# A change to a kernel

A Trainium2 kernel in Tile. Each change is traced through the code before it is run; then its result is given, and at the end why.

## The inputs

From the reference program:

~~~python
D_MODEL = 1024
BATCH = 1
SEQ = 256
DEPTH = 1
HEAD_DIM = 64
ATTN_HEADS = 8
ATTN_WIDTH = ATTN_HEADS * HEAD_DIM
ROPE_DIM = HEAD_DIM // 4
ROPE_THETA = 500000.0
DILATED_PATTERNS = ((128, 1), (512, 4), (2048, 16))
HG_HEADS = 4
HG_EXPAND = 128
HG_VDIM = 128
HG_KDIM = HG_HEADS * HG_EXPAND
HG_WIDTH = HG_HEADS * HG_VDIM
HG_CHUNK = 64
MIX_WIDTH = ATTN_WIDTH + HG_WIDTH
IN_SIZES = (ATTN_WIDTH, ATTN_WIDTH, ATTN_WIDTH, HG_KDIM, HG_KDIM, HG_WIDTH, HG_WIDTH)
IN_COLS = sum(IN_SIZES)
D_FF = 2816
EPS = 1e-6
NEG_INF = -1e30
DEPTH_2 = 2
CHUNK = 64
D_A = D_MODEL // 2
S5_H = 16
S5_G = D_A // S5_H
S5_P = 64
DT_MIN = 1e-3
DT_MAX = 1e-1
D_B = D_MODEL - D_A
POOL_WINDOWS = (2, 4, 8, 16)
POOL_GROUPS = len(POOL_WINDOWS)
POOL_C = D_B // POOL_GROUPS
SB_HEADS = 16
SB_HEAD_DIM = D_MODEL // SB_HEADS
SB_BLOCK = 128
N_EXPERTS = 16
N_EXPERT_GROUPS = 4
EXPERTS_PER_GROUP = N_EXPERTS // N_EXPERT_GROUPS
TOP_K = 2
D_EXPERT = 512
PLE_DIM = 256
LN_EPS = 1e-5
F32 = jnp.float32
def setup_inputs(seed=0):
    out = dict(first_inputs(seed))
    for name, value in second_inputs(seed + 1).items():
        if name != "x":
            out[name + "_2"] = value
    return out
def setup_inputs(seed=0):
    import zlib
    import numpy as np
    out = dict(_drawn_inputs(seed))
    spreads = {}
    factors = {'q_norm': 3.985,
     'k_norm': 4.227,
     's5_lambda_re_2': 64.0,
     's5_b_re_2': 3.438,
     'ffn2_norm': 3.438,
     's5_b_im_2': 6.584,
     's5_c_re_2': 2.778,
     's5_c_im_2': 3.234,
     'ln_ffn_g_2': 2.814,
     'ln_ffn_b_2': 2.954}
    for name, (base, spread) in spreads.items():
        noise = np.random.default_rng([zlib.crc32(name.encode()), seed]).standard_normal(out[name].shape)
        drawn = base * np.exp(spread * noise) if base else spread * noise
        out[name] = jnp.asarray(drawn.astype(out[name].dtype))
    for name, factor in factors.items():
        out[name] = (out[name] * factor).astype(out[name].dtype)
    return out
~~~

## The kernel

This version passes the check below. Parts that the changes do not touch are left out, as marked.

~~~python
from contextlib import ExitStack
import concourse.bass as bass
import concourse.tile as tile
from concourse import mybir
from concourse._compat import with_exitstack
F32 = mybir.dt.float32
F32R = mybir.dt.float32r
BF = mybir.dt.bfloat16
I32 = mybir.dt.int32
AF = mybir.ActivationFunctionType
OP = mybir.AluOpType
AX = mybir.AxisListType
P = 128
D = 1024
T = 256
DFF = 2816
NE = 16
DE = 512
CAP = 64
ALPHA = 4.0 ** 0.25
NEG = -1e30
C_ROPE, C_POOL, C_IOTA = 0, 32, 96
O_UNEG, O_LT, O_HG, O_LOW, O_CNT = 0, 128, 256, 384, 400
NCST, NONCE = 160, 784
V_HGO, V_PSC, V_LB0, V_LB1, V_D, V_LRE, V_LIM, V_LDT = 0, 1, 5, 9, 13, 17, 33, 49
V_G = 65
NVEC = 153
G_FFN1, G_MIX, G_FFN2 = 8, 9, 10
RING, RING3, H3 = 11, 13, 6
SPLIT = 832
PLE = (0, 0, 0, 2, 5, 8)
S5 = ("U0 U0 O0 U1 O0 O1 U1 O1 O2 V0 O2 V0 W0 W1 O3 V1 O3 V1 W2 W3 Y0 Y0 Y1 Y1 p0 p1 Y2 Y2 P4 Y3 Y3 G0 G1 "
      "P5 G2 G3 p2 p3 P6 L0 L1 L2 L3 P7 P0 P1")
MIX = ("q0 q0 q0 q0 q0 q1 q1 q1 q1 q1 A0 A1 A0 v0 A0 A1 v0 v0 v0 h0 A1 A0 h0 A0 h0 A1 A1 h0 f0 f0 A2 f0 "
       "f0 A2 d0 i0 A3 A2 A3 i0 A2 A2 A3 A3 A3 i0 i0 r0 g0 r0 r0 r0 g0 r0 g0 r0 g0 r0 P0 g0 P1 g0 P2 P3 "
       "P4 P5")
STICK = ("V0 V0 V0 V0 Q0 Q0 Q0 Q0 A0 Q1 Q1 A0 A1 Q1 A0 Q1 A1 A0 A1 A2 Q2 Q2 A1 A2 Q2 A3 A3 A2 Q2 A3 A2 A3 "
         "A4 V1 A5 V1 A4 V1 A4 V1 A5 A4 Q3 Q3 A5 Q3 Q3 A6 A5 P0 A7 P1 A6 P2 A6 P3 A7 A6 P4 A7 A7 P5")
@with_exitstack
def transformer_kernel(ctx: ExitStack, tc: tile.TileContext, A, out, stop=None):
    nc = tc.nc
    PE, V, S, G = nc.tensor, nc.vector, nc.scalar, nc.gpsimd
    cpool = ctx.enter_context(tc.tile_pool(name="cst", bufs=1))
    hpool = ctx.enter_context(tc.tile_pool(name="h", bufs=8))
    rpool = ctx.enter_context(tc.tile_pool(name="r", bufs=RING))
    xpool = ctx.enter_context(tc.tile_pool(name="x", bufs=4))
    qpool = ctx.enter_context(tc.tile_pool(name="q", bufs=9))
    mpool = ctx.enter_context(tc.tile_pool(name="m", bufs=1))
    spool = ctx.enter_context(tc.tile_pool(name="s", bufs=7))
    psum = ctx.enter_context(tc.tile_pool(name="ps", bufs=4, space=bass.MemoryType.PSUM))
    pacc = ctx.enter_context(tc.tile_pool(name="pa", bufs=4, space=bass.MemoryType.PSUM))
    def tl(pool, tag, cols, shape, dt, name, bufs=None):
        n = 1
        for s in shape:
            n *= s
        assert n <= cols, (name, shape)
        t = pool.tile([P, cols], dt, tag=tag, name=name, bufs=bufs)
        t = t[:, :n]
        if len(shape) == 2:
            t = t.rearrange("p (a b) -> p a b", b=shape[1])
        elif len(shape) == 3:
            t = t.rearrange("p (a b c) -> p a b c", b=shape[1], c=shape[2])
        elif len(shape) == 4:
            t = t.rearrange("p (a b c d) -> p a b c d", b=shape[1], c=shape[2], d=shape[3])
        return t
    cur = {}
    def H(shape, dt=F32, name="h"):
        return tl(hpool, "h", 1024, shape, dt, name)
    def M(shape, dt=F32, name="m", wide=None):
        if wide is None and cur["both"]:
            cur["m_n"] = (cur.get("m_n", -1) + 1) % (H3 + RING3)
            wide = cur["m_n"] >= H3
        if wide:
            return tl(mpool, "r3", 1024, shape, dt, name, RING3)
        return tl(mpool, "m", 1024, shape, dt, name, H3)
    cur["both"] = True
    def X(shape, dt=F32, name="x"):
        return tl(xpool, "x", 1024, shape, dt, name)
    def XH(shape, dt=F32, name="xh"):
        return tl(xpool, "xh", 1024, shape, dt, name)
    def Q(shape, dt=F32, name="q"):
        return tl(qpool, "q", 512, shape, dt, name)
    def SM(shape, dt=F32, name="s"):
        return tl(spool, "s", 64, shape, dt, name)
    def PT(shape, name="pt"):
        return tl(psum, "t", 512, shape, F32, name)
    def PA(shape, name="pa"):
        return tl(pacc, "a", 512, shape, F32, name)
    LEAD_FIRST = [G,V,V,G]
    LEAD_MIX, LEAD_FFN, LEAD_S5, LEAD_STICK = [G, V, V, V], [G, V, V, V], [G, G, G, G], [G,G]
    LEND = [X, XH] * 4 + [H] * 4
    def fb(ap):
        return ap.bitcast(F32)
    first = XH([P], name="first")
    vec = cpool.tile([P, NVEC], F32, name="vec")
    cst = cpool.tile([P, NCST], F32, name="cst")
    xt = [H([D], name=f"x{i}") for i in range(2)]
    grow = X([D], name="rows")
    one = XH([P], name="one")[:1, :]
    V.memset(one, 1.0)
    nc.sync.dma_start(xt[0], A["x"][:P, :])
    S.dma_start(grow[:1, :], A["ln"][G_FFN1:G_FFN1 + 1, :])
    nc.sync.dma_start(xt[1], A["x"][P:, :])
    S.dma_start(first, A["first"][:, :P])
    S.dma_start(vec, A["first"][:, P:])
# ... lines 106 to 110 left out
    cm05 = cpool.tile([P, 4], F32, name="cm05")
    G.memset(cm05, -0.5)
    qkn = cpool.tile([P, 144], F32, name="qkn")
    hgm = cpool.tile([P, P], mybir.dt.uint8, name="hgm")
    low = cpool.tile([P, 16], mybir.dt.uint8, name="low")
    identr = cpool.tile([P, P], F32R, name="identr")
    ident = fb(identr)
    G.tensor_copy(identr, first)
    mone = cpool.tile([P, 1], F32R, name="mone")
    uneg = cpool.tile([P, P], F32R, name="uneg")
    oneb = cpool.tile([P, 1], BF, name="oneb")
    ltb = cpool.tile([P, P], BF, name="ltb")
    rw = cpool.tile([P, 8, NE], F32, name="rw")
    def late_constants():
        once = M([O_CNT], name="once")
        for i in (G.dma_start(once, A["once"][:, :O_CNT]), G.dma_start(cst, A["cst"]), G.dma_start(qkn, A["qkn"].to_broadcast([P, 144])),
                  G.dma_start(rw, A["router_w"])):
            after(i, cur["g"])
        G.tensor_copy(hgm, once[:, O_HG:O_HG + P])
        G.tensor_copy(low, once[:, O_LOW:O_LOW + 16])
        G.tensor_copy(uneg, once[:, O_UNEG:O_UNEG + P])
        G.memset(once[:, :1], -1.0)
        G.tensor_copy(mone, once[:, :1])
        G.memset(oneb, 1.0)
        G.tensor_copy(ltb, once[:, O_LT:O_LT + P])
    specs = []
    def rows(ap, r0, nr, c0, ncol):
        return ap[r0:r0 + nr * P, c0:c0 + ncol].rearrange("(k p) f -> p k f", p=P)
    def ffn_specs(n):
        w1, w3, w2 = A[n + "_w1"], A[n + "_w3"], A[n + "_w2"]
        for g in range(12):
            if g < 11:
                for w in (w1, w3):
                    for k in range(2):
                        specs.append(rows(w, k * 512, 4, g * 256, 256))
            if g > 0:
                for k in range(2):
                    specs.append(rows(w2, (g - 1) * 256 + k * P, 1, 0, 1024))
    def nat_specs(w, c0):
        for k in range(4):
            specs.append(rows(w, k * 256, 2, c0, 512))
    def tr_specs(w, c0):
        for k in range(2):
            specs.append(rows(w, k * 512, 4, c0, 256))
    def out_specs(w, nk=8):
        for k in range(nk):
            specs.append(rows(w, k * P, 1, 0, 1024))
# ... lines 158 to 178 left out
        def up(w, p):
            for k in range(4):
                for e in (2 * p, 2 * p + 1):
                    specs.append(rows(A[w][i, e], k * 256, 2, 0, 512))
# ... lines 183 to 197 left out
    moe_specs(0)
    for n in dict.fromkeys(STICK.split()):
        c = int(n[1])
        if n[0] == "V":
# ... lines 202 to 205 left out
    out_specs(A["sb_out"])
    moe_specs(1)
    class Stream:
        def __init__(self):
            self.n, self.pos, self.tiles, self.loads = 0, 0, [], []
            self.ring, self.third, self.lent = 0, None, {}
        def slot(self, shape, name):
            if self.n in self.lent:
                return self.lent[self.n](shape, F32, name)
            self.ring += 1
            if self.third is not None and (self.ring - self.third - 1) % (RING + RING3) < RING3:
                return tl(mpool, "r3", 1024, shape, F32, name, RING3)
            return tl(rpool, "r", 1024, shape, F32, name)
        def depth(self):
            return RING + sum(n >= self.pos for n in self.lent) + (0 if self.third is None else RING3)
        def ahead(self, n):
            while self.n < min(len(specs), self.pos + n):
                ap = specs[self.n]
                t = self.slot([ap.shape[1], ap.shape[2]], f"w{self.n}")
                self.loads.append(nc.sync.dma_start(t, ap))
                self.tiles.append(t)
                self.n += 1
        def widen(self):
            self.third = self.ring
            cur["both"] = False
        def lend(self, slots, skip=0):
            self.lent.update((self.n + skip + i, slot) for i, slot in enumerate(slots))
            self.ahead(self.depth() - 1)
        def next(self):
            self.pos += 1
            self.ahead(1 if self.n < self.pos else 0)
            t = self.tiles[self.pos - 1]
            self.ahead(self.depth() - 1)
            return t
    W = Stream()
    def wsplit(eng=V):
        t = W.next()
        sh = list(t.shape[1:])
        hi, lo = XH(sh, F32R, "whi"), X(sh, F32R, "wlo")
        a = S.activation(hi, t, AF.Copy)
        if cur.get("lead_act"):
            behind = cur["lead_act"].pop(0)
            if behind:
                after(a, behind)
        if cur.get("lead"):
            eng = cur["lead"].pop(0)
            i = eng.tensor_tensor(lo, t, fb(hi), op=OP.subtract)
            if eng is V:
                after(i, cur["hold"])
            if eng is G:
                if "pow" in cur:
                    after(i, cur["pow"])
                cur["g"] = i
            return hi, lo
        i = eng.tensor_tensor(lo, t, fb(hi), op=OP.subtract)
        if eng is V and "hold" in cur:
            after(i, cur["hold"])
        return hi, lo
    def after(i, j):
        tc.add_manual_dep(i.ins, j.ins.name, mybir.DependencyInfo(
            mybir.DependencyClass.NoSync, mybir.DependencyReason.DATA), reason="order")
    def tables(name):
        i = S.preload_act_table_set(name)
        if "act" in cur:
            after(i, cur["act"])
    def split_to(hi, lo, src, scale=1.0):
        cur["act"] = S.activation(hi, src, AF.Copy if isinstance(scale, float) else AF.Identity, scale=scale)
        if isinstance(scale, float) and scale == 1.0:
            return V.tensor_tensor(lo, src, fb(hi), op=OP.subtract)
        return V.scalar_tensor_tensor(lo, src, scale, fb(hi), op0=OP.mult, op1=OP.subtract)
    def pinned(i):
        if "pin" in cur:
            if cur["pin"] is not None:
                after(i, cur["pin"])
            cur["pin"] = i
    def mm3(o, lh, ll, rh, rl, start, stop):
        pinned(PE.matmul(o, lh, rh, start=start, stop=False))
        pinned(PE.matmul(o, lh, rl, start=False, stop=False))
        pinned(PE.matmul(o, ll, rh, start=False, stop=stop))
    def mm(o, l, r, start=True, stop=True, **kw):
        pinned(PE.matmul(o, l, r, start=start, stop=stop, **kw))
    def rpow(o, i, eps):
        n = i.shape[-1]
        t = SM([n], name="rp")
        V.tensor_scalar(t, i, eps, None, op0=OP.add)
        cur["pow"] = G.tensor_tensor(o, t, cm05[:, :n], op=OP.pow)
    def rpow_wide(o, i, eps):
        x, t = SM([i.shape[-1]], name="rx"), SM([i.shape[-1]], name="rt")
        V.tensor_scalar(x, i, eps, None, op0=OP.add)
        S.activation(o, x, AF.Ln)
        S.activation(o, o, AF.Exp, scale=-0.5)
        V.tensor_tensor(t, o, o, op=OP.mult)
        V.scalar_tensor_tensor(t, t, -0.5, x, op0=OP.mult, op1=OP.mult)
        V.scalar_tensor_tensor(o, t, 1.5, o, op0=OP.add, op1=OP.mult)
    def transposed(src, name="xT"):
        hi = [H([4, T], F32R, name + "h") for _ in range(2)]
        lo = [H([4, T], F32R, name + "l") for _ in range(2)]
# ... lines 303 to 310 left out
        return ([hi[k // 4][:, k % 4, :] for k in range(8)], [lo[k // 4][:, k % 4, :] for k in range(8)])
    def gains(row, n, behind=None):
        cur["gains"] = [H([D], name="gain") for _ in range(n)]
        for r in range(n):
            i = (nc.sync if behind else G).dma_start(cur["gains"][r], A["ln"][row + r:row + r + 1, :].to_broadcast([P, D]))
            if behind:
                after(i, behind)
    def rms_T(x, before=None):
        w = cur["gains"] if len(cur["gains"]) == 2 else [cur["gains"][0][:, j * 512:(j + 1) * 512] for j in range(2)]
        xn = [[Q([512], name="xn") for _ in range(2)] for _ in range(2)]
# ... lines 321 to 336 left out
        return transposed(xn)
    def ffn(x, next_gains, hooks={}, before=None):
        xh, xl = rms_T(x, before)
        cur["lead"] = LEAD_FFN[:] if before else LEAD_FIRST[:]
# ... lines 341 to 346 left out
        def second(*groups):
            ws = [(g, hh, hl, k) + wsplit() for g, hh, hl in groups for k in range(2)]
            for i in range(2):
                c = slice(i * P, (i + 1) * P)
                order = [(w, j) for w in ws for j in range(2)]
                for (g, hh, hl, k, wh, wl), j in order:
                        d = slice(j * 512, (j + 1) * 512)
                        mm3(acc[i][j], hh[:, k, c], hl[:, k, c], wh[:, 0, d], wl[:, 0, d],
                            g == 0 and k == 0, g == 10 and k == 1)
        prev = []
        for g in range(11):
# ... lines 358 to 373 left out
            hh, hl = Q([2, T], F32R, "hh"), Q([2, T], F32R, "hl")
            split_to(hh, hl, s)
            prev.append((g, hh, hl))
            if 0 < g < 10:
                second(prev.pop(0))
        second(*prev)
        def finish(i):
            for j in range(2):
                c = slice(j * 512, (j + 1) * 512)
                V.scalar_tensor_tensor(x[i][:, c], acc[i][j], 0.5, x[i][:, c], op0=OP.mult, op1=OP.add)
        return finish
    def natural_units(xh, xl):
        ps = [PA([512], name="nat") for _ in range(2)]
        for kk in range(4):
            wh, wl = wsplit()
            for k2 in range(2):
                k = kk * 2 + k2
                for i in range(2):
                    c = slice(i * P, (i + 1) * P)
                    mm3(ps[i], xh[k][:, c], xl[k][:, c], wh[:, k2, :], wl[:, k2, :], k == 0, k == 7)
            if kk < 3:
                yield
        return ps
    def transp_units(xh, xl):
        ws = [wsplit() for _ in range(2)]
        p = PA([2, T], name="tr")
        for sub in range(2):
            c = slice(sub * P, (sub + 1) * P)
            for k in range(8):
                wh, wl = ws[k // 4]
                mm3(p[:, sub, :], wh[:, k % 4, c], wl[:, k % 4, c], xh[k], xl[k], k == 0, k == 7)
            if sub == 0:
                yield
        return p
    def run(program, parts):
        gens = {}
        for n in program.split():
            if n not in gens:
                gens[n] = parts[n[0]](int(n[1]))
            next(gens[n], None)
        for n, g in gens.items():
            for _ in g:
                assert False, n
    def whole(units):
        try:
            while True:
                next(units)
        except StopIteration as e:
            return e.value
    def natural(xh, xl):
        return whole(natural_units(xh, xl))
    def transp(xh, xl):
        return whole(transp_units(xh, xl))
    class Project:
        def __init__(self, n=8):
            self.acc = [[PA([512], name="oacc") for _ in range(2)] for _ in range(2)]
            self.k, self.n = 0, n
        def add(self, *chunks):
            ws = [wsplit() for _ in chunks]
            for i in range(2):
                order = [(n, j) for n in range(len(chunks)) for j in range(2)]
                for n, j in order:
                        mh, ml = chunks[n]
                        c = slice(j * 512, (j + 1) * 512)
                        k = self.k + n
                        mm3(self.acc[i][j], mh[:, i * P:(i + 1) * P], ml[:, i * P:(i + 1) * P],
                            ws[n][0][:, 0, c], ws[n][1][:, 0, c], k == 0, k == self.n - 1)
            self.k += len(chunks)
        def finish(self, x, scale):
            def f(i):
                for j in range(2):
                    c = slice(j * 512, (j + 1) * 512)
                    V.scalar_tensor_tensor(x[i][:, c], x[i][:, c], scale, self.acc[i][j], op0=OP.mult, op1=OP.add)
                return x[i][:, :512], x[i][:, 512:]
            return f
    def project_out(chunks, x, scale, last=3):
        pr = Project(len(chunks))
        for c in chunks[:-last]:
            pr.add(c)
        pr.add(*chunks[-last:])
        return pr.finish(x, scale)
    def mixer(x, before):
        xh, xl = rms_T(x, before)
        cur["lead"] = LEAD_MIX[:]
# ... lines 458 to 509 left out
        G.tensor_scalar(negm, count, 0.0, NEG, op0=OP.is_equal, op1=OP.mult)
        av = M([2, 512], name="av")
        hi = M([2, 512], name="hi")
        def values(d):
            def f(c):
                ps = yield from natural_units(xh, xl)
                for i in range(2):
                    S.copy(d[:, i, :], ps[i])
            return f
# ... lines 519 to 565 left out
        V.tensor_scalar(lb[:, 1], lb[:, 0], -1.0, 1.0, op0=OP.mult, op1=OP.add)
        def queries(_):
            for g in range(2):
                p = yield from transp_units(xh, xl)
                S.copy(hq[:, 2 * g:2 * g + 2, :], p)
                if g == 0:
                    yield
        def gates(_):
            for g in range(2):
                p = yield from transp_units(xh, xl)
                cur["act"] = S.activation(a[:, 2 * g:2 * g + 2, :], p, AF.Sigmoid)
                if g == 0:
                    yield
# ... lines 579 to 665 left out
        pj = []
        def project(k):
            if not pj:
                pj.append(Project())
            pj[0].add(*(chunks[j] for j in ((k,) if k < 5 else (5, 6, 7))))
            yield
        run(MIX, {"q": qk, "v": values(av), "i": values(hi), "h": queries, "f": gates, "d": decays, "A": attention,
                  "r": recurrence, "g": outputs, "P": project})
        return pj[0].finish(x, 1.0)
    def cmul(orr, oi, ar, ai, br, bi, tmp, eng=None):
        e = eng or V
        e.tensor_tensor(tmp[0], ar, br, op=OP.mult)
        e.tensor_tensor(tmp[1], ai, bi, op=OP.mult)
        e.tensor_tensor(orr, tmp[0], tmp[1], op=OP.subtract)
        e.tensor_tensor(tmp[0], ar, bi, op=OP.mult)
        e.tensor_tensor(tmp[1], ai, br, op=OP.mult)
        return e.tensor_tensor(oi, tmp[0], tmp[1], op=OP.add)
    def s5_prep(pr):
# ... lines 684 to 692 left out
        def bcast(q):
            return q[:, :, None].to_broadcast([P, 16, 32])
# ... lines 695 to 727 left out
        def powers():
            cmul(*pw[1], lbr, lbi, lbr, lbi, t, G)
            cmul(*pw[2], *pw[1], lbr, lbi, t, G)
            cmul(*pw[3], *pw[1], *pw[1], t, G)
            G.tensor_tensor(r4, mag, mag, op=OP.mult)
            G.tensor_tensor(r4, r4, r4, op=OP.mult)
            cmul(*un[0], cs, sn, cs, sn, t, G)
            cmul(*un[1], *un[0], *un[0], t, G)
# ... lines 736 to 748 left out
                        G.tensor_copy(pr["ws"][o][:, ri, :, 3 - n, :], cur_[ri][:, 4 * o:4 * o + 4, :])
# ... lines 750 to 776 left out
        def outputs():
            pr["cy"] = [M([2, 16, 32], name="cy", wide=n < 2) for n in range(4)]
            c = pr["bc"][1]
            for n in range(4):
                tmp = M([2, 16, 32], name="ctmp", wide=True)
                tmp = [tmp[:, 0], tmp[:, 1]]
                cy = pr["cy"][n]
                cmul(cy[:, 0], cy[:, 1], c[:, 0], c[:, 1], bcast(pw[n][0]), bcast(pw[n][1]), tmp, G)
                V.tensor_scalar(cy[:, 1], cy[:, 1], -1.0, None, op0=OP.mult)
        def tables():
            E = pr["E"] = [M([16, 64], name="er", wide=True), M([16, 64], name="ei", wide=True)]
            tmp = M([2, 16, 32], name="etmp", wide=True)
            tmp = [tmp[:, 0], tmp[:, 1]]
            G.memset(E[0][:, :, 0:1], 1.0)
            G.memset(E[1][:, :, 0:1], 0.0)
            u = un[1]
            for k in range(6):
                n = 1 << k
                tt = [q[:, :, :n] for q in tmp]
                ub = [q[:, :, None].to_broadcast([P, 16, n]) for q in u]
                cmul(E[0][:, :, n:2 * n], E[1][:, :, n:2 * n], E[0][:, :, :n], E[1][:, :, :n], ub[0], ub[1], tt, G)
                if k < 5:
                    w = un[k % 2]
                    cmul(*w, *u, *u, t, G)
                    u = w
            R4 = pr["R4"] = M([16, 64], name="r4", wide=True)
            V.tensor_copy(R4, r4[:, :, None].to_broadcast([P, 16, 64]))
            V.memset(R4[:, :, 0:1], 0.0)
        return {0: [params], 1: [powers], 2: [inputs], 4: [kernels(0)], 5: [kernels(1)], 6: [kernels(2)],
                7: [kernels(3)], 8: [outputs], 9: [tables]}
    def s5_pool(x, pr, before):
        for i in range(2):
            before(i)
        xh, xl = transposed(x)
# ... lines 811 to 878 left out
        def inputs(c):
            p = yield from transp_units(xh, xl)
            S.copy(us[:, c], p)
            uT.append(us[:, c])
        def pool_inputs(c):
            p = yield from transp_units(xh, xl)
            vT.append(Q([2, T], name="vT"))
            S.copy(vT[c], p)
# ... lines 887 to 889 left out
        def pool(g):
            p = PT([T], name="pool")
            mm(p, pw[:, g, :], pooled[g])
            split_to(mh[1][:, g, :], ml[1][:, g, :], p, vec[:, V_PSC + g:V_PSC + g + 1])
            yield
        def gelu(o):
            y = yg[o // 2][:, o % 2, :]
            S.activation(y, y, AF.Gelu_apprx_tanh)
            split_to(yh[:, o, :], yl[:, o, :], y)
            yield
# ... lines 900 to 913 left out
        po = []
        def project(n):
            if not po:
                po.append(Project())
            po[0].add(*((mh[k // 4][:, (k % 4), :], ml[k // 4][:, (k % 4), :]) for k in ((n,) if n != 1 else (1, 2, 3))))
            yield
        run(S5, {"U": inputs, "V": pool_inputs, "O": octet, "W": windows, "Y": output, "p": pool, "G": gelu, "L": glu,
                 "P": project})
        return po[0].finish(x, ALPHA)
    def ln_stats(halves, eps):
        st = SM([2, 6], name="bst")
        mv = SM([2], name="bmv")
        r = SM([2], name="brs")
        for j in range(2):
            cur["bn"] = V.bn_stats(st[:, j, :], halves[j])
        V.bn_aggr(mv, st.rearrange("p a b -> p (a b)"))
        rpow(r[:, 0:1], mv[:, 1:2], eps)
        cur["hold"] = V.scalar_tensor_tensor(r[:, 1:2], mv[:, 0:1], -1.0, r[:, 0:1], op0=OP.mult, op1=OP.mult)
        return r[:, 0:1], r[:, 1:2], mv[:, 0:1]
    def column(row, k):
        return vec[:, V_G + 8 * row + k:V_G + 8 * row + k + 1]
    def layer_norm_T(x, before, row, eps, then=None):
        qs, hi, lo = [[], []], [], []
        def allocate():
            hi.extend(H([4, T], F32R, "xTh") for _ in range(2))
            lo.extend(H([4, T], F32R, "xTl") for _ in range(2))
        def split(i):
            tk = slice(i * P, (i + 1) * P)
            for kk in range(2):
                split_to(hi[kk][:, :, tk], lo[kk][:, :, tk], qs[i][kk])
        def chunks():
            return ([hi[k // 4][:, k % 4, :] for k in range(8)], [lo[k // 4][:, k % 4, :] for k in range(8)])
        def later():
            allocate()
            split(0)
            split(1)
            return chunks(), (hi, lo)
        if not then:
            allocate()
        for i in range(2):
            halves = before(i)
            r, m, _ = ln_stats(halves, eps)
            cur["z"] = S.activation(x[i][:, :512], halves[0], AF.Identity, scale=r, bias=m)
            cur["zv"] = V.tensor_scalar(x[i][:, 512:], halves[1], r, m, op0=OP.mult, op1=OP.add)
        for i in range(2):
            if then:
                then(-1 - i, qs)
            for kk in range(2):
                p = PT([4, P], name="xTp")
                for k in range(4):
                    cur["xTp"] = PE.transpose(p[:, k, :], x[i][:, (4 * kk + k) * P:(4 * kk + k + 1) * P], ident)
                q = Q([4, P], name="xTq")
                qs[i].append(q)
                for k in range(4):
                    g, b = column(row, 4 * kk + k), column(row + 1, 4 * kk + k)
                    if kk and not (then and i == 0):
                        a = V.tensor_scalar(q[:, k, :], p[:, k, :], g, b, op0=OP.mult, op1=OP.add)
                        if not then:
                            cur["hold"] = a
                    else:
                        cur["q"] = S.activation(q[:, k, :], p[:, k, :], AF.Identity, scale=g, bias=b)
            if then:
                then(i, qs)
            else:
                split(i)
        if then:
            then(2, qs)
            return later
        return chunks()
    def layer_norm_out(before, eps):
        g, b = cur["gains"]
        o = [H([D], name="o") for _ in range(2)]
        halves = [before(i) for i in range(2)]
        stats = [ln_stats(halves[i], eps) for i in range(2)]
        for i in range(2):
            r, m, mean = stats[i]
            c = slice(SPLIT, D)
            S.activation(o[i][:, c], halves[i][1][:, SPLIT - 512:], AF.Identity, scale=r, bias=m)
            G.tensor_tensor(o[i][:, c], o[i][:, c], g[:, c], op=OP.mult)
            G.tensor_tensor(o[i][:, c], o[i][:, c], b[:, c], op=OP.add)
            for c, h in ((slice(0, 512), halves[i][0]), (slice(512, SPLIT), halves[i][1][:, :SPLIT - 512])):
                after(V.scalar_tensor_tensor(o[i][:, c], h, mean, g[:, c], op0=OP.subtract, op1=OP.mult), cur["bn"])
            for c in (slice(0, SPLIT),):
                V.scalar_tensor_tensor(o[i][:, c], o[i][:, c], r, b[:, c], op0=OP.mult, op1=OP.add)
                nc.sync.dma_start(out[i * P:(i + 1) * P, c], o[i][:, c])
            nc.sync.dma_start(out[i * P:(i + 1) * P, SPLIT:], o[i][:, SPLIT:])
    def onehot(rk, q):
        oh = Q([2, 4 * CAP], F32R, "oh")
        iota = cst[:, C_IOTA:C_IOTA + CAP][:, None, :].to_broadcast([P, 4, CAP])
        for t in range(2):
            V.tensor_tensor(oh[:, t, :].rearrange("p (e s) -> p e s", s=CAP), iota,
                            rk[:, t, 4 * q:4 * q + 4, None].to_broadcast([P, 4, CAP]), op=OP.is_equal)
        return oh
    def router(p, parts):
# ... lines 1008 to 1017 left out
        def better(v, n):
            ge, gt = Q([n, 4, 4], name="ge"), Q([n, 4, 4], name="gt")
            a, b = v[:, :, None, :].to_broadcast([P, n, 4, 4]), v[:, :, :, None].to_broadcast([P, n, 4, 4])
            V.tensor_tensor(ge, a, b, op=OP.is_ge)
            V.tensor_tensor(gt, a, b, op=OP.is_gt)
            V.copy_predicated(ge.rearrange("p n a b -> p n (a b)"), low[:, None, :].to_broadcast([P, n, 16]),
                              gt.rearrange("p n a b -> p n (a b)"))
            c = SM([n, 4], name="better")
            V.tensor_reduce(c.rearrange("p n a -> p (n a)"), ge.rearrange("p n a b -> p (n a) b"), axis=AX.X, op=OP.add)
            return c
# ... lines 1028 to 1031 left out
        V.tensor_scalar(one, one, 0.5, None, op0=OP.is_lt)
        ob = spool.tile([P, 2, NE], BF, tag="ob", name="ob", bufs=2)
# ... lines 1034 to 1050 left out
        ci = spool.tile([P, 1], I32, tag="ci", name="ci", bufs=2)
        V.tensor_copy(ci, cn)
        V.tensor_tensor(sc, sc, ob, op=OP.mult)
        ws = SM([2], name="wsum")
        V.tensor_reduce(ws, sc, axis=AX.X, op=OP.add)
# ... lines 1056 to 1058 left out
        V.tensor_scalar(late, rk, float(CAP), None, op0=OP.is_ge)
# ... lines 1060 to 1074 left out
    def ple_projection(i, pro):
# ... lines 1076 to 1078 left out
        def part(t, j):
            def f(act, pe=None):
                c = slice(j * 512, (j + 1) * 512)
                p = PA([512], name="pro")
                for k in range(2):
                    a = PE.matmul(p, pt[:, k, t * P:(t + 1) * P], pj[k][:, 0, c], start=k == 0, stop=k == 1)
                    if pe:
                        after(a, cur[pe])
                a = S.activation(pro[t][:, c], p, AF.Copy, scale=1.0 / ALPHA)
                after(a, cur[act])
            return f
        return [part(t, j) for t in range(2) for j in range(2)]
    def moe_layer(i, x, before, row, eps, next_gains):
        pro = [M([D], name="pro") for _ in range(2)]
        nh = [M([D], F32R, "nh") for _ in range(2)]
        nl = [M([D], F32R, "nl") for _ in range(2)]
        parts = ple_projection(i, pro)
        xg = {}
        def gather(q, oh):
            xs = [H([4, T], name="xg") for _ in range(2)]
            for k2 in range(4):
                p = PT([2, T], name="xgp")
                for s in range(2):
                    k = 2 * k2 + s
                    for n, (t, src) in enumerate(((0, nh), (0, nl), (1, nh), (1, nl))):
                        mm(p[:, s, :], src[t][:, k * P:(k + 1) * P],
                           oh[q][:, t, :],
# ... lines 1106 to 1141 left out
        def up(p, h, chunks=range(4)):
            for kk in chunks:
                ws = [W.next() for _ in range(2)]
                for k2 in range(2):
                    k = 2 * kk + k2
                    for e in range(2):
                        c = (p % 2) * P + e * 64
                        mm(h[e * 64:(e + 1) * 64, :], xg[p // 2, k][:, c:c + 64], ws[e][:, k2, :],
                           start=k == 0, stop=k == 7)
        def hidden(h1, h3):
            s = Q([512], name="es")
            S.activation(s, h1, AF.Silu)
            V.tensor_tensor(s, s, h3, op=OP.mult)
            return s
        def hidden_T(s):
            ht = PT([4, P], name="ehT")
            for f in range(4):
                pinned(PE.transpose(ht[:, f, :], s[:, f * P:(f + 1) * P], ident))
            hT = Q([4, P], name="ehTs")
            S.copy(hT, ht)
            return hT
        def down(p, hT, sg):
            ys = [PT([512], name="ey") for _ in range(2)]
            y = [(Q([512], F32R, "yh"), Q([512], F32R, "yl")) for _ in range(2)]
            def part(f, j, ws):
                for e in range(2):
                    mm(ys[j][e * 64:(e + 1) * 64, :], hT[:, f, e * 64:(e + 1) * 64],
                       ws[e][:, 0, j * 512:(j + 1) * 512], start=f == 0, stop=f == 3)
            if p < 7:
                for f in range(4):
                    ws = [W.next() for _ in range(2)]
                    for j in range(2):
                        part(f, j, ws)
                for j in range(2):
                    split_to(*y[j], ys[j], sg)
            else:
                wf = [[W.next() for _ in range(2)] for _ in range(4)]
                for j in range(2):
                    for f in range(4):
                        part(f, j, wf[f])
                    split_to(*y[j], ys[j], sg)
            return y
        def combine(p, y, o):
            if p < last:
                for t in range(2):
                    cs = [PT([512], name="early") for _ in range(2)]
                    for n in range(2):
                        for j in range(2):
                            mm(cs[j], o[:, t * P:(t + 1) * P], y[j][n], start=n == 0, stop=n == 1)
                    for j in range(2):
                        d = slice(j * 512, (j + 1) * 512)
                        if p == 0:
                            V.tensor_copy(x[t][:, d], cs[j])
                        else:
                            V.tensor_tensor(x[t][:, d], x[t][:, d], cs[j], op=OP.add)
            else:
                for j, t in ((j, t) for j in range(2) for t in range(2)):
                    for n in range(2):
                        mm(comb[t][j], o[:, t * P:(t + 1) * P], y[j][n], start=p == last and n == 0,
                           stop=p == 7 and n == 1, skip_group_check=True)
        last = len(PLE) - 3
        acc = [[PA([512], name="gacc") for _ in range(2)] for _ in range(2)]
        def gate(k):
            wh, wl = wsplit(G)
            for t in range(2):
                for j in range(2):
                    c = slice(j * 512, (j + 1) * 512)
                    tk = slice(t * P, (t + 1) * P)
                    mm3(acc[t][j], xTh[k][:, tk], xTl[k][:, tk], wh[:, 0, c], wl[:, 0, c], k == 0, k == 7)
        def embedding():
            for t in range(2):
                for j in range(2):
                    c = slice(j * 512, (j + 1) * 512)
                    g = Q([512], name="pg")
                    S.activation(g, acc[t][j], AF.Sigmoid)
                    V.tensor_tensor(g, g, pro[t][:, c], op=OP.mult)
                    V.tensor_tensor(x[t][:, c], x[t][:, c], g, op=OP.add)
        def residual():
            for kk in range(2):
                yT = [Q([2, T], name="yT") for _ in range(2)]
                for n in range(2):
                    c = slice(2 * n, 2 * n + 2)
                    V.tensor_tensor(yT[n], fb(whole_h[kk])[:, c], fb(whole_l[kk])[:, c], op=OP.add)
                for t in range(2):
                    pn = PT([4, P], name="yn")
                    for k in range(4):
                        pinned(PE.transpose(pn[:, k, :], yT[k // 2][:, k % 2, t * P:(t + 1) * P], ident))
                    d = slice(kk * 512, (kk + 1) * 512)
                    V.tensor_tensor(x[t][:, d], x[t][:, d], pn.rearrange("p a b -> p (a b)"), op=OP.add)
        def collect():
            for t in range(2):
                xs = XH([D], F32R, "acch"), X([D], F32R, "accl")
                split_to(*xs, x[t])
                for part in xs:
                    for j in range(2):
                        mm(comb[t][j], identr, part[:, j * 512:(j + 1) * 512], start=False, stop=False,
                           skip_group_check=True)
        cur["pin"] = None
# ... lines 1240 to 1244 left out
        for p in range(8):
            if p == 4:
                del cur["pin"]
                v = nc.values_load(ci[0:1, 0:1], min_val=0, max_val=T)
                with tc.If(v > CAP):
                    overflow(i, x, nh, nl, late, row)
                cur["pin"] = None
            if p == 0:
                h1 = PT([512], name="h1")
                up(1, h1)
            if p % 2 and p < 7:
                oh.append(onehot(rk, (p + 1) // 2))
                gather((p + 1) // 2, oh)
            if p == 1:
                x[:] = [H([D], name="acc") for _ in range(2)]
            if p == last + 1:
                residual()
                comb = [[PA([512], name="comb") for _ in range(2)] for _ in range(2)]
            if p > 0:
                combine(p - 1, y, o)
            if p == 7:
                collect()
            hT = hidden_T(s)
            o, sg = slots_T(oh, sc, p)
            if 0 < p < 7:
                h1 = PT([512], name="h1")
                up(p + 1, h1)
            if p == 7:
                gains(*next_gains, W.loads[W.pos + 7])
            y = down(p, hT, sg)
            if p == 0:
                (xTh, xTl), (whole_h, whole_l) = xT()
            if p <= last:
                for k in range(*PLE[p + 1:p + 3]):
                    gate(k)
            if p == last:
                embedding()
            if p < 7:
                h3 = PT([512], name="h3")
                up(p + 1, h3)
                s = hidden(h1, h3)
        combine(7, y, o)
        del cur["pin"]
        return lambda t: comb[t]
    def overflow(i, x, nh, nl, late, row):
        xf = [XH([D], name="of") for _ in range(2)]
        for t in range(2):
            V.tensor_tensor(xf[t], fb(nh[t]), fb(nl[t]), op=OP.add)
        xT = [XH([4, T], name="ofT") for _ in range(2)]
        for k in range(8):
            p = PT([2, P], name="ofp")
            for t in range(2):
                PE.transpose(p[:, t, :], xf[t][:, k * P:(k + 1) * P], ident)
            S.activation(xT[k // 4][:, k % 4, :], p.rearrange("p a b -> p (a b)"), AF.Identity,
                         scale=column(row, k), bias=column(row + 1, k))
        for e in range(NE):
            hT = X([4, T], name="ofh")
            for f2 in range(2):
                hs = []
                for w in ("moe_w1", "moe_w3"):
                    p = PT([2, T], name="ofh")
                    ws = [X([4, T], name="ofw") for _ in range(2)]
                    for k in range(2):
                        nc.sync.dma_start(ws[k], rows(A[w][i, e], k * 512, 4, f2 * 256, 256))
                    for s in range(2):
                        for k in range(8):
                            mm(p[:, s, :], ws[k // 4][:, k % 4, s * P:(s + 1) * P], xT[k // 4][:, k % 4, :],
                               start=k == 0, stop=k == 7)
                    hs.append(p)
                h = hT[:, 2 * f2:2 * f2 + 2, :]
                S.activation(h, hs[0], AF.Silu)
                V.tensor_tensor(h, h, hs[1], op=OP.mult)
            w2 = [x_([D], name="of2") for x_ in (X, X, XH, XH)]
            for f in range(4):
                nc.sync.dma_start(w2[f], A["moe_w2"][i, e, f * P:(f + 1) * P, :])
            for t in range(2):
                ys = [PT([512], name="ofy") for _ in range(2)]
                for f in range(4):
                    for j in range(2):
                        mm(ys[j], hT[:, f, t * P:(t + 1) * P], w2[f][:, j * 512:(j + 1) * 512],
                           start=f == 0, stop=f == 3)
                for j in range(2):
                    c = slice(j * 512, (j + 1) * 512)
                    V.scalar_tensor_tensor(x[t][:, c], ys[j], late[:, t, e:e + 1], x[t][:, c],
                                           op0=OP.mult, op1=OP.add)
    def stick(x, before, row, eps):
        xh, xl = layer_norm_T(x, before, row, eps)
        cur["lead"] = LEAD_STICK[:]
        cur["lead_act"] = [None] * 2 + [cur["act"]] * 2
        for t in range(2):
            for n, op in enumerate((OP.mult, OP.add)):
                G.tensor_tensor(x[t], x[t], cur["gains"][n], op=op)
        tables("natural_log_exp_and_others")
        kT = [M([4, T], name="skT") for _ in range(2)]
        qT = [M([4, T], name="sqT") for _ in range(2)]
        av = [M([D], name="sv") for _ in range(2)]
        oh, ol = {}, {}
        def values(c):
            ps = yield from natural_units(xh, xl)
            for t in range(2):
                S.copy(av[t][:, c * 512:(c + 1) * 512], ps[t])
        def queries(c):
            p = yield from transp_units(xh, xl)
            S.activation(qT[c // 2][:, 2 * (c % 2):2 * (c % 2) + 2, :], p, AF.Copy, scale=0.125)
            yield
            p = yield from transp_units(xh, xl)
            S.copy(kT[c // 2][:, 2 * (c % 2):2 * (c % 2) + 2, :], p)
        pr_ = []
        def project(k):
            if not pr_:
                pr_.append(Project(8))
            ks = (k,) if k < 5 else (5, 6, 7)
            pr_[0].add(*((oh[j // 4][:, j % 4, :], ol[j // 4][:, j % 4, :]) for j in ks))
            yield
        def pair(pr):
            kk = kT[pr // 4][:, pr % 4, :]
            qq = qT[pr // 4][:, pr % 4, :]
# ... lines 1362 to 1371 left out
            def causal(t):
                G.affine_select(t[:, 0:3:2, :], t[:, 0:3:2, :], pattern=[[0, 2], [1, P]], base=0,
                                channel_multiplier=-1, compare_op=OP.is_gt, fill=0.0)
# ... lines 1375 to 1382 left out
            for h in range(2):
                for n, t in enumerate(parts[h]):
                    mm(z[h], uneg, t, start=False, stop=False, skip_group_check=True)
                    mm(z[h][:, 1, :], mone.to_broadcast([P, P]), t[:, 2, :], start=False, stop=n == 1, skip_group_check=True)
                S.activation(w[h], z[h], AF.Exp)
                causal(w[h])
                yield
            for n, (b, c) in enumerate(((0, 0), (0, 1), (1, 2))):
                for h in range(2):
                    v = slice((2 * pr + h) * 64, (2 * pr + h + 1) * 64)
                    mm(po[min(n, 1)][h * 64:(h + 1) * 64, :], av[b][:, v], w[h][:, c, :], start=False,
                       stop=n != 1, skip_group_check=True)
            if pr % 4 == 0:
                oh[pr // 4], ol[pr // 4] = H([4, T], F32R, "soh"), H([4, T], F32R, "sol")
            for i in range(2):
                tk = slice(i * P, (i + 1) * P)
                split_to(oh[pr // 4][:, pr % 4, tk], ol[pr // 4][:, pr % 4, tk], po[i])
        run(STICK, {"V": values, "Q": queries, "A": pair, "P": project})
        return pr_[0].finish(x, ALPHA)
    def dump(x):
        for i in range(2):
            nc.sync.dma_start(out[i * P:(i + 1) * P, :], x[i])
    W.ahead(RING)
    def both(f):
        f(0)
        f(1)
        dump(xt)
    f = ffn(xt, (G_MIX, 1), {1: [late_constants]})
    if stop == "ffn1":
        return both(f)
    f = mixer(xt, f)
    if stop == "mix":
        return both(f)
    prep = {}
    f = ffn(xt, None, s5_prep(prep), f)
    if stop == "ffn2":
        return both(f)
    f = s5_pool(xt, prep, f)
    W.widen()
    eps = (1e-5, 1e-5 / ALPHA ** 2)
    f = moe_layer(0, xt, f, 0, eps[0], (2, 2))
    f = stick(xt, f, 2, eps[1])
    f = moe_layer(1, xt, f, 4, eps[0], (6, 2))
    layer_norm_out(f, eps[1])
def _constants():
    import numpy as np
    c = np.zeros((P, NCST), np.float32)
# ... lines 1430 to 1467 left out
    def put(c, m):
        v[:, c:c + m.shape[0]] = m.T
# ... lines 1470 to 1496 left out
def kernel(**inputs):
# ... lines 1498 to 1503 left out
    for name, a in _arrays({k: _np.asarray(v) for k, v in inputs.items()}).items():
        arrays[f"in_{name}"] = a
        aps[name] = nc.dram_tensor(f"in_{name}", a.shape, mybir.dt.from_np(a.dtype), kind="ExternalInput").ap()
    o = nc.dram_tensor("out_0", (T, D), F32, kind="ExternalOutput").ap()
# ... lines 1508 to 1512 left out
~~~

## The check

Each version is built for the chip and then run in the instruction-level simulator with its race detector on. The run must end, and the outputs must be finite and agree with the reference within bounds. A version can fail by a data race, a semaphore race, a deadlock, NaN or inf, wrong values, a read of memory that it has not written, or a refusal by the build. The simulator fills memory that was never written with NaN and refuses most reads of bytes that still belong to an earlier tile. Tile gives a tile its slot at its first write; tiles of one tag take their slots in the order in which the code first writes them, while other ready work may be reordered; a deadlock over slots is found when the kernel is built.

## Change 1, to the kernel above

~~~diff
--- before.py
+++ after.py
@@ -34,7 +34,7 @@
 MIX = ("q0 q0 q0 q0 q0 q1 q1 q1 q1 q1 A0 A1 A0 v0 A0 A1 v0 v0 v0 h0 A1 A0 h0 A0 h0 A1 A1 h0 f0 f0 A2 f0 "
        "f0 A2 d0 i0 A3 A2 A3 i0 A2 A2 A3 A3 A3 i0 i0 r0 g0 r0 r0 r0 g0 r0 g0 r0 g0 r0 P0 g0 P1 g0 P2 P3 "
        "P4 P5")
-STICK = ("V0 V0 V0 V0 Q0 Q0 Q0 Q0 A0 Q1 Q1 A0 A1 Q1 A0 Q1 A1 A0 A1 A2 Q2 Q2 A1 A2 Q2 A3 A3 A2 Q2 A3 A2 A3 "
+STICK = ("V0 V0 R0 V0 V0 Q0 Q0 Q0 Q0 A0 Q1 Q1 A0 A1 Q1 A0 Q1 A1 A0 A1 A2 Q2 Q2 A1 A2 Q2 A3 A3 A2 Q2 A3 A2 A3 "
          "A4 V1 A5 V1 A4 V1 A4 V1 A5 A4 Q3 Q3 A5 Q3 Q3 A6 A5 P0 A7 P1 A6 P2 A6 P3 A7 A6 P4 A7 A7 P5")
 @with_exitstack
 def transformer_kernel(ctx: ExitStack, tc: tile.TileContext, A, out, stop=None):
@@ -87,7 +87,7 @@
     def PA(shape, name="pa"):
         return tl(pacc, "a", 512, shape, F32, name)
     LEAD_FIRST = [G,V,V,G]
-    LEAD_MIX, LEAD_FFN, LEAD_S5, LEAD_STICK = [G, V, V, V], [G, V, V, V], [G, G, G, G], [G,G]
+    LEAD_MIX, LEAD_FFN, LEAD_S5 = [G, V, V, V], [G, V, V, V], [G, G, G, G]
     LEND = [X, XH] * 4 + [H] * 4
     def fb(ap):
         return ap.bitcast(F32)
@@ -209,6 +209,7 @@
         def __init__(self):
             self.n, self.pos, self.tiles, self.loads = 0, 0, [], []
             self.ring, self.third, self.lent = 0, None, {}
+            self.held = False
         def slot(self, shape, name):
             if self.n in self.lent:
                 return self.lent[self.n](shape, F32, name)
@@ -235,14 +236,17 @@
             self.pos += 1
             self.ahead(1 if self.n < self.pos else 0)
             t = self.tiles[self.pos - 1]
-            self.ahead(self.depth() - 1)
+            if not self.held:
+                self.ahead(self.depth() - 1)
             return t
     W = Stream()
     def wsplit(eng=V):
+        if cur.get("ready"):
+            return cur["ready"].pop(0)
         t = W.next()
         sh = list(t.shape[1:])
         hi, lo = XH(sh, F32R, "whi"), X(sh, F32R, "wlo")
-        a = S.activation(hi, t, AF.Copy)
+        a = cur["whi"] = S.activation(hi, t, AF.Copy)
         if cur.get("lead_act"):
             behind = cur["lead_act"].pop(0)
             if behind:
@@ -257,7 +261,7 @@
                     after(i, cur["pow"])
                 cur["g"] = i
             return hi, lo
-        i = eng.tensor_tensor(lo, t, fb(hi), op=OP.subtract)
+        i = cur["wlo"] = eng.tensor_tensor(lo, t, fb(hi), op=OP.subtract)
         if eng is V and "hold" in cur:
             after(i, cur["hold"])
         return hi, lo
@@ -382,9 +386,18 @@
                 c = slice(j * 512, (j + 1) * 512)
                 V.scalar_tensor_tensor(x[i][:, c], acc[i][j], 0.5, x[i][:, c], op0=OP.mult, op1=OP.add)
         return finish
-    def natural_units(xh, xl):
+    def natural_units(xh, xl, halves=0):
         ps = [PA([512], name="nat") for _ in range(2)]
-        for kk in range(4):
+        ws = [wsplit() for _ in range(halves)]
+        for i in range(2):
+            c = slice(i * P, (i + 1) * P)
+            for kk, (wh, wl) in enumerate(ws):
+                for k2 in range(2):
+                    k = kk * 2 + k2
+                    mm3(ps[i], xh[k][:, c], xl[k][:, c], wh[:, k2, :], wl[:, k2, :], k == 0, k == 7)
+        for _ in range(halves):
+            yield
+        for kk in range(halves, 4):
             wh, wl = wsplit()
             for k2 in range(2):
                 k = kk * 2 + k2
@@ -1088,7 +1101,7 @@
                 after(a, cur[act])
             return f
         return [part(t, j) for t in range(2) for j in range(2)]
-    def moe_layer(i, x, before, row, eps, next_gains):
+    def moe_layer(i, x, before, row, eps, next_gains, ahead=0):
         pro = [M([D], name="pro") for _ in range(2)]
         nh = [M([D], F32R, "nh") for _ in range(2)]
         nl = [M([D], F32R, "nl") for _ in range(2)]
@@ -1176,10 +1189,15 @@
                     split_to(*y[j], ys[j], sg)
             else:
                 wf = [[W.next() for _ in range(2)] for _ in range(4)]
+                if ahead:
+                    cur["ready"] = [wsplit() for _ in range(ahead)]
                 for j in range(2):
                     for f in range(4):
                         part(f, j, wf[f])
-                    split_to(*y[j], ys[j], sg)
+                    lo = split_to(*y[j], ys[j], sg)
+                    if ahead:
+                        after(cur["act"], cur["whi"])
+                        after(lo, cur["wlo"])
             return y
         def combine(p, y, o):
             if p < last:
@@ -1218,14 +1236,10 @@
                     V.tensor_tensor(x[t][:, c], x[t][:, c], g, op=OP.add)
         def residual():
             for kk in range(2):
-                yT = [Q([2, T], name="yT") for _ in range(2)]
-                for n in range(2):
-                    c = slice(2 * n, 2 * n + 2)
-                    V.tensor_tensor(yT[n], fb(whole_h[kk])[:, c], fb(whole_l[kk])[:, c], op=OP.add)
                 for t in range(2):
                     pn = PT([4, P], name="yn")
                     for k in range(4):
-                        pinned(PE.transpose(pn[:, k, :], yT[k // 2][:, k % 2, t * P:(t + 1) * P], ident))
+                        pinned(PE.transpose(pn[:, k, :], whole[kk][:, k, t * P:(t + 1) * P], ident))
                     d = slice(kk * 512, (kk + 1) * 512)
                     V.tensor_tensor(x[t][:, d], x[t][:, d], pn.rearrange("p a b -> p (a b)"), op=OP.add)
         def collect():
@@ -1249,6 +1263,7 @@
                 with tc.If(v > CAP):
                     overflow(i, x, nh, nl, late, row)
                 cur["pin"] = None
+                W.held = False
             if p == 0:
                 h1 = PT([512], name="h1")
                 up(1, h1)
@@ -1269,7 +1284,7 @@
             if 0 < p < 7:
                 h1 = PT([512], name="h1")
                 up(p + 1, h1)
-            if p == 7:
+            if p == 7 and next_gains:
                 gains(*next_gains, W.loads[W.pos + 7])
             y = down(p, hT, sg)
             if p == 0:
@@ -1278,8 +1293,12 @@
                 for k in range(*PLE[p + 1:p + 3]):
                     gate(k)
             if p == last:
+                whole = [X([4, T], name="whole") for _ in range(2)]
+                for kk in range(2):
+                    V.tensor_tensor(whole[kk], fb(whole_h[kk]), fb(whole_l[kk]), op=OP.add)
                 embedding()
             if p < 7:
+                W.held = p == 3
                 h3 = PT([512], name="h3")
                 up(p + 1, h3)
                 s = hidden(h1, h3)
@@ -1329,18 +1348,20 @@
                                            op0=OP.mult, op1=OP.add)
     def stick(x, before, row, eps):
         xh, xl = layer_norm_T(x, before, row, eps)
-        cur["lead"] = LEAD_STICK[:]
-        cur["lead_act"] = [None] * 2 + [cur["act"]] * 2
-        for t in range(2):
-            for n, op in enumerate((OP.mult, OP.add)):
-                G.tensor_tensor(x[t], x[t], cur["gains"][n], op=op)
+        cur["lead_act"] = [cur["act"]] * 2
         tables("natural_log_exp_and_others")
         kT = [M([4, T], name="skT") for _ in range(2)]
         qT = [M([4, T], name="sqT") for _ in range(2)]
         av = [M([D], name="sv") for _ in range(2)]
         oh, ol = {}, {}
+        def residual(_):
+            gains(row, 2, W.loads[-1])
+            for t in range(2):
+                for n, op in enumerate((OP.mult, OP.add)):
+                    G.tensor_tensor(x[t], x[t], cur["gains"][n], op=op)
+            yield
         def values(c):
-            ps = yield from natural_units(xh, xl)
+            ps = yield from natural_units(xh, xl, 0 if c else 2)
             for t in range(2):
                 S.copy(av[t][:, c * 512:(c + 1) * 512], ps[t])
         def queries(c):
@@ -1397,7 +1418,7 @@
             for i in range(2):
                 tk = slice(i * P, (i + 1) * P)
                 split_to(oh[pr // 4][:, pr % 4, tk], ol[pr // 4][:, pr % 4, tk], po[i])
-        run(STICK, {"V": values, "Q": queries, "A": pair, "P": project})
+        run(STICK, {"V": values, "Q": queries, "A": pair, "P": project, "R": residual})
         return pr_[0].finish(x, ALPHA)
     def dump(x):
         for i in range(2):
@@ -1420,7 +1441,7 @@
     f = s5_pool(xt, prep, f)
     W.widen()
     eps = (1e-5, 1e-5 / ALPHA ** 2)
-    f = moe_layer(0, xt, f, 0, eps[0], (2, 2))
+    f = moe_layer(0, xt, f, 0, eps[0], None, 2)
     f = stick(xt, f, 2, eps[1])
     f = moe_layer(1, xt, f, 4, eps[0], (6, 2))
     layer_norm_out(f, eps[1])
~~~

### Trace

1. The diff, in order.
   - `STICK` gains one unit `R0` after two `V0`.
   - `LEAD_STICK` is removed.
   - `Stream` gets `held`, and `next()` skips its look-ahead while it is set.
   - `wsplit` may return a pair from `cur["ready"]`, and it records `cur["whi"]` and `cur["wlo"]`.
   - `natural_units` gets `halves`, which takes several weight pairs first with the token half outermost (two `PA` banks).
   - `moe_layer` gets `ahead`. At p == 7 it splits weights early (tags `xh`, `x`) and adds order edges.
   - `residual()` reads new tiles `whole` instead of `yT` from `Q`.
   - `W.held` is set at p == 3 and cleared at p == 4 after the If.
   - `gains` at p == 7 becomes conditional.
   - `whole = [X([4, T]) ...]` is written at p == last (tag `x`, 4 slots).
   - `stick` moves its gain loads and the two GpSimd operations per `x[t]` into a unit, and shortens `lead_act`.
   - The call for layer 0 passes `None, 2`.

2. `STICK` and `natural_units(…, 2)`. The first `next` on V0 takes two pairs, runs k = 0..3 for i = 0 and then i = 1, and yields. The second returns from the second `yield`. `R0` runs once up to its `yield`, and the drain loop of `run` ends it without another yield. The third V0 does kk = 2 and yields. The fourth does kk = 3 and returns `ps`, so `values` copies. k == 0 starts once per bank and k == 7 stops once. `ps[0]` and `ps[1]` are separate bank tiles, so the bit clearing of `first_mm`, which the Trainium skill's PSUM page gives as whole bank by quadrant, touches only its own group. The count closes.

3. `cur["ready"]`. The two pairs are taken after the eight `W.next()` of `wf`, so in spec order they are the first two weights of `stick`. They are popped first in, first out by the first two `wsplit()` calls, which V0 makes. No `wsplit` lies between: `combine`, `collect` and `layer_norm_T` call none. Tag `x` at that time: `collect` wrote two `accl` tiles, read by earlier `mm` calls, and the two `wlo` take the other two or released slots. The tag holds 4 and the need is 4 at most. The edges put the ACT and Vector splits of y behind splits that come earlier in the code, so no backward edge arises.

4. `lead_act`. The old list had two `None` for the first two splits and then two real entries. The first two pairs now return before the pop, so a two-entry list serves the third and fourth. With `cur["lead"]` gone or already empty, the split goes to Vector behind `cur["hold"]`. `layer_norm_T` set that earlier. Closed.

5. Gains in `stick`. `gains(row, 2, …)` has row = 2, the same pair `(2, 2)` as before. `W.loads[-1]` exists. The two H tiles are written before GpSimd reads them, and tracked dependencies order x[t] after the transposes that read it. H holds x (2), xTh/xTl (4) and gains (2), 8 of 8. The `soh`/`sol` tiles come later, when GpSimd has finished with the gains. Closed. `A["ln"]` row contents come through `_arrays`, which is partly left out; the indices are unchanged.

6. `held`. `up(4, h3)` at p = 3 calls `next()` eight times. Before it `self.n` is about 23 ahead of `pos` in the layer (RING 11 + RING3 13, minus 1), so `self.tiles[self.pos - 1]` exists each time, and `self.ahead(1 if self.n < self.pos else 0)` covers the rest. After the If the next call catches up. No index fails.

7. `whole`. `last = len(PLE) - 3` is 3. At p = 3, after the gates, Vector writes `whole[0]` and `whole[1]`, each [P, 1024] of tag `x`, which has `bufs=4`. The only reader is `residual()`, called under `if p == last + 1`, at p = 4. In that iteration the code first executes `if p == 4:` … `with tc.If(v > CAP): overflow(...)`, and `residual()` follows it. Both tiles are therefore live through the whole If block, leaving 2 slots of tag `x` inside it.

8. Does `overflow` fit in 2 slots? Its X tiles: `hT = X([4, T], name="ofh")` per expert, `ws = [X(...) for _ in range(2)]` per weight, and two of `w2`. By hand, e = 0:
   - f2 = 0, `moe_w1`: ws[0], ws[1] take both free slots; freed after their matmuls.
   - f2 = 0, `moe_w3`: the same two slots, freed again.
   - `S.activation(h, hs[0], AF.Silu)` first writes hT, which takes one slot and keeps it until the down products.
   - f2 = 1, `moe_w1`: ws[0] takes the last slot. ws[1] finds whole[0], whole[1], hT and ws[0] in place.

9. Can one of those four be freed? `whole` is freed by transposes placed after the If, and Tile schedules an If as a discrete unit whose instructions are not interleaved with outside ones. hT is freed by `mm(ys[j], hT…)`, which needs its second half, computed from this same ws pair. ws[0] is read by `s` = 0, k = 0..3 and again by `s` = 1, k = 0..3. Between them stand `s` = 0, k = 4..7, which read ws[1]. Could the `s` = 1 matmuls be moved ahead? They write `p[:, 1, :]` in the same bank tile as `p[:, 0, :]`, and same-bank TensorE accesses are kept in queue order. So ws[0] waits for ws[1], and ws[1] waits for a slot: a cycle.

10. Could runtime values avoid it? The block is built whatever `v` turns out to be, so slots must be found for it at build time. Before the change the tag held hT + 2 ws = 3 of 4, and `w2` added two X to hT, also 3. With `whole` both come to 5 of 4. At the `w2` place too, whole, hT and w2[0] fill the tag. `held` affects only ring loads and frees nothing of tag `x`.

11. Could `whole` be written only after the If? Its adds first write `whole` ahead of the If, and tiles of one tag take their slots in the order in which the code first writes them, so they belong to the code in front of it. Taking `residual` itself in front would require moving work across the block.

12. Weighing. Steps 2 to 6 close. Steps 7 to 10 give five live tiles for four slots in a block every build schedules, so the forecast is a slot deadlock found when the kernel is built. What remains uncertain is whether the builder moves the transposes or the second-half matmuls forward.

Verdict before the run: it deadlocks (chance of passing: 8 in 100).

### Result

The version deadlocked.

~~~text
DeadlockException: Deadlock detected!
Tile ofw_7747 (needed by I-7706, BassTileConditionalBlock from kernel.py::1263) is waiting for a slot of tag 'x' of pool 'x' (bufs=4); only 2 of that tag's slots are held (by whole_7652, whole_7653), but this control-flow block can't start until as many are free as its body uses.
Tile w332_9753 (needed by I-9754, InstDMACopy from kernel.py::226) is waiting for a slot of tag 'r' of pool 'r' (bufs=11); all of that tag's slots are held by w308_7540, w309_7542, w323_9735, w324_9737, w325_9739, w326_9741, w327_9743, w328_9745, w329_9747, w330_9749, w331_9751.
Tile w334_9761 (needed by I-9762, InstDMACopy from kernel.py::226) is waiting for a slot of tag 'r3' of pool 'm' (bufs=13); all of that tag's slots are held by w310_7548, w311_7550, w312_7562, w313_7564, w314_7570, w315_7572, w316_7578, w317_7580, w318_7586, w319_7588, w320_7598, w321_7616, w322_7634.
If the tiles on a line above must be live at the same time, raise bufs= for their tag or give some of them another tag.
  line 1529, in kernel: with _tile.TileContext(nc) as tc:
~~~

## Trying a fix

Steps 7 to 9 found it: `whole_7652` and `whole_7653` hold two of the four `x` slots while block I-7706 needs `ofw_7747`. The `r` and `r3` lines list loads queued behind it. The repair must write `whole` after the block, beside its only reader.

~~~diff
--- before.py
+++ after.py
@@ -1236,4 +1236,7 @@
                     V.tensor_tensor(x[t][:, c], x[t][:, c], g, op=OP.add)
         def residual():
+            whole = [X([4, T], name="whole") for _ in range(2)]
+            for kk in range(2):
+                V.tensor_tensor(whole[kk], fb(whole_h[kk]), fb(whole_l[kk]), op=OP.add)
             for kk in range(2):
                 for t in range(2):
@@ -1294,7 +1297,4 @@
                     gate(k)
             if p == last:
-                whole = [X([4, T], name="whole") for _ in range(2)]
-                for kk in range(2):
-                    V.tensor_tensor(whole[kk], fb(whole_h[kk]), fb(whole_l[kk]), op=OP.add)
                 embedding()
             if p < 7:
~~~

First writes of tag `x` keep code order, so `whole` cannot take a slot before the block's tiles. The gates' low parts are released by then, and `overflow` again has four slots. The `H` tiles behind `whole_h` and `whole_l` live across the block as before the change, and `overflow` makes no new `H` tile. `whole` ends before `collect`. A fault hidden later, around the early splits or the moved gains, remains the main risk. Chance of passing: 85 in 100.

The patched version passed the check.

The run confirms that the block can be scheduled once `whole` no longer lives across it; the patched version was not run on a chip. The patch cures the fault for the check. It gives up the adds ahead of the block: `whole_h` and `whole_l` stay live across it. "The repair must write `whole` after the block" is too strong: the tiles could also be written and read in front of the block or, where there is room, span it under another tag, as the message suggests. The check needed no other change.

## Why change 1 failed

The rule comes from the message: a control-flow block "can't start until as many are free as its body uses". At its peak `overflow` needs at least three slots of tag `x`: `hT` with two `ws`, or `hT` with two of `w2`.

In the kernel before the change, `residual` made `yT` with `Q` after the block and read `whole_h` and `whole_l`, which are of tag `h`. Nothing of tag `x` crossed the If on its account.

On a chip. The build stops while the instructions are being ordered, so no program exists and nothing reaches a chip.

The trace in hindsight. Steps 7 and 8 decided it, and step 10's sum, 5 of 4, recounts correctly. The cycle of step 9 inside the body is not needed: the message shows the block refused entry as a whole, before any wait inside it. Step 9's rule of the discrete unit does not by itself keep later work behind the If: by their numbers, `w323_9735` and the loads after it were traced after the block, and they already hold slots. The transposes cannot pass it because `pn` is of tag `t`, of which `overflow` writes tiles earlier in the code. Of the doubts in step 12, the one on the transposes is settled: they were not moved in front. The second-half matmuls lie inside the body, which was never entered. Step 5's remark on `_arrays` rested on left-out lines and decided nothing. The patched version keeps the changes that steps 2 to 6 closed, and passes with them; no run tested them one by one.

To carry over. When a tile's writer and last reader lie on opposite sides of a `tc.If`, add the tiles held across the block to all the tiles that the block's body uses of that tag, each tile counted once, and compare with `bufs`, even if the branch is rarely taken.
